# Reordered tail of the expert weight stream, with the interleaved per-expert steps re-timed to match

A Trainium2 kernel in Tile, reviewed for correctness before it was run.

## The reference

~~~python
import math
import jax, jax.numpy as jnp
from jax import lax
import numpy as np
D_MODEL = 1024
BATCH = 1
SEQ = 1024
DEPTH = 1
CHUNK = 64
D_MIX = 2 * D_MODEL
SSD_WIDTH = D_MIX // 2
SSD_HEAD_DIM = 64
SSD_HEADS = SSD_WIDTH // SSD_HEAD_DIM
SSD_GROUPS = 2
SSD_HPG = SSD_HEADS // SSD_GROUPS
SSD_STATE = 128
SSD_CONV = 4
SSD_CONV_CH = SSD_WIDTH + 2 * SSD_GROUPS * SSD_STATE
SC_WIDTH = D_MIX - SSD_WIDTH
SC_GROUP_DIM = 64
SC_GROUPS = SC_WIDTH // SC_GROUP_DIM
SC_CONV = 3
IN_COLS = SSD_WIDTH + SSD_CONV_CH + SSD_HEADS + 3 * SC_WIDTH
N_EXPERT_GROUPS = 4
EXPERTS_PER_GROUP = 8
N_EXPERTS = N_EXPERT_GROUPS * EXPERTS_PER_GROUP
TOP_K_IN_GROUP = 2
D_FF_EXPERT = D_MODEL // 2
EXPERT_BLOCK = 128
EPS = 1e-6
kernel_name = "hymba_ssd_shortconv_hiermoe_layer"
def rmsnorm(x, g):
    xf = x.astype(jnp.float32)
    y = xf * lax.rsqrt(jnp.mean(xf * xf, axis=-1, keepdims=True) + EPS)
    return (y * g.astype(jnp.float32)).astype(x.dtype)
def grouped_rmsnorm(x, g, n_groups):
    shp = x.shape
    xf = x.astype(jnp.float32).reshape(*shp[:-1], n_groups, shp[-1] // n_groups)
    y = xf * lax.rsqrt(jnp.mean(xf * xf, axis=-1, keepdims=True) + EPS)
    return (y.reshape(shp) * g.astype(jnp.float32)).astype(x.dtype)
def causal_depthwise_conv(x, w):
    k = w.shape[0]
    return lax.conv_general_dilated(
        x, w[:, None, :].astype(x.dtype), window_strides=(1,), padding=[(k - 1, 0)],
        dimension_numbers=("NWC", "WIO", "NWC"), feature_group_count=x.shape[-1])
def ssd_chunked_scan(x, dt, a, bmat, cmat):
    bsz, seqlen = x.shape[0], x.shape[1]
    nc = seqlen // CHUNK
    f32 = jnp.float32
    xdt = (x.astype(f32) * dt[..., None]).reshape(bsz, nc, CHUNK, SSD_GROUPS, SSD_HPG, SSD_HEAD_DIM)
    bc = bmat.astype(f32).reshape(bsz, nc, CHUNK, SSD_GROUPS, SSD_STATE)
    cc = cmat.astype(f32).reshape(bsz, nc, CHUNK, SSD_GROUPS, SSD_STATE)
    a_dt = (dt * a.astype(f32)).reshape(bsz, nc, CHUNK, SSD_GROUPS, SSD_HPG)
    ac = jnp.cumsum(a_dt, axis=2).transpose(0, 1, 3, 4, 2)
    seg = ac[..., :, None] - ac[..., None, :]
    causal = jnp.tril(jnp.ones((CHUNK, CHUNK), dtype=bool))
    decay_in = jnp.exp(jnp.where(causal, seg, -jnp.inf))
    cb = jnp.einsum("bclgn,bcsgn->bcgls", cc, bc)
    y_diag = jnp.einsum("bcgls,bcgrls,bcsgrp->bclgrp", cb, decay_in, xdt)
    decay_to_end = jnp.exp(ac[..., -1:] - ac)
    states = jnp.einsum("bclgn,bcgrl,bclgrp->bcgrpn", bc, decay_to_end, xdt)
    chunk_decay = jnp.exp(ac[..., -1])
    def step(carry, inp):
        st, dec = inp
        return carry * dec[..., None, None] + st, carry
    init = jnp.zeros((bsz, SSD_GROUPS, SSD_HPG, SSD_HEAD_DIM, SSD_STATE), f32)
    _, prev = lax.scan(step, init, (jnp.moveaxis(states, 1, 0), jnp.moveaxis(chunk_decay, 1, 0)))
    prev = jnp.moveaxis(prev, 0, 1)
    y_off = jnp.einsum("bclgn,bcgrpn,bcgrl->bclgrp", cc, prev, jnp.exp(ac))
    return (y_diag + y_off).reshape(bsz, seqlen, SSD_HEADS, SSD_HEAD_DIM)
def hybrid_mixer(hn, w_in, ssd_conv_w, ssd_conv_b, dt_bias, a_log, d_skip, ssd_norm,
                 sc_conv_w, sc_norm, w_out):
    bsz, seqlen, _ = hn.shape
    proj = hn @ w_in
    o1 = SSD_WIDTH
    o2 = o1 + SSD_CONV_CH
    o3 = o2 + SSD_HEADS
    o4 = o3 + SC_WIDTH
    o5 = o4 + SC_WIDTH
    z, xbc, dt_raw, sc_b, sc_c, sc_v = jnp.split(proj, [o1, o2, o3, o4, o5], axis=-1)
    xbc = jax.nn.silu(causal_depthwise_conv(xbc, ssd_conv_w) + ssd_conv_b)
    xs, bm, cm = jnp.split(xbc, [SSD_WIDTH, SSD_WIDTH + SSD_GROUPS * SSD_STATE], axis=-1)
    dt = jax.nn.softplus(dt_raw.astype(jnp.float32) + dt_bias.astype(jnp.float32))
    a = -jnp.exp(a_log.astype(jnp.float32))
    xh = xs.reshape(bsz, seqlen, SSD_HEADS, SSD_HEAD_DIM)
    y = ssd_chunked_scan(xh, dt, a,
                         bm.reshape(bsz, seqlen, SSD_GROUPS, SSD_STATE),
                         cm.reshape(bsz, seqlen, SSD_GROUPS, SSD_STATE))
    y = y + d_skip.astype(jnp.float32)[:, None] * xh.astype(jnp.float32)
    y = y.reshape(bsz, seqlen, SSD_WIDTH).astype(hn.dtype)
    ssd_out = grouped_rmsnorm(y * jax.nn.silu(z), ssd_norm, SSD_GROUPS)
    sc = sc_b * causal_depthwise_conv(sc_c * sc_v, sc_conv_w)
    sc_out = grouped_rmsnorm(sc, sc_norm, SC_GROUPS)
    return jnp.concatenate([ssd_out, sc_out], axis=-1) @ w_out
def hierarchical_moe(hn, w_router_group, w_router_expert, w_gate, w_up, w_down):
    bsz, seqlen, d = hn.shape
    tokens = hn.reshape(-1, d)
    n = tokens.shape[0]
    g_logits = (tokens @ w_router_group).astype(jnp.float32)
    g_probs = jax.nn.softmax(g_logits, axis=-1)
    g_idx = jnp.argmax(g_logits, axis=-1)
    g_w = jnp.take_along_axis(g_probs, g_idx[:, None], axis=1)
    e_logits = jnp.einsum("nd,gde->nge", tokens, w_router_expert).astype(jnp.float32)
    e_sel = jnp.take_along_axis(e_logits, g_idx[:, None, None], axis=1)[:, 0]
    top_v, top_i = lax.top_k(e_sel, TOP_K_IN_GROUP)
    gates = g_w * jax.nn.softmax(top_v, axis=-1)
    expert_id = (g_idx[:, None] * EXPERTS_PER_GROUP + top_i).reshape(-1).astype(jnp.int32)
    token_id = jnp.repeat(jnp.arange(n, dtype=jnp.int32), TOP_K_IN_GROUP)
    gate_flat = gates.reshape(-1)
    m = n * TOP_K_IN_GROUP
    order = jnp.argsort(expert_id)
    sorted_e = expert_id[order]
    counts = jnp.bincount(expert_id, length=N_EXPERTS)
    padded_counts = ((counts + EXPERT_BLOCK - 1) // EXPERT_BLOCK) * EXPERT_BLOCK
    padded_end = jnp.cumsum(padded_counts)
    padded_start = padded_end - padded_counts
    start = jnp.cumsum(counts) - counts
    rank = jnp.arange(m, dtype=jnp.int32) - start[sorted_e]
    dest = padded_start[sorted_e] + rank
    p_rows = ((m + N_EXPERTS * EXPERT_BLOCK + EXPERT_BLOCK - 1) // EXPERT_BLOCK) * EXPERT_BLOCK
    n_blocks = p_rows // EXPERT_BLOCK
    row_token = jnp.zeros((p_rows,), jnp.int32).at[dest].set(token_id[order])
    row_gate = jnp.zeros((p_rows,), jnp.float32).at[dest].set(gate_flat[order])
    block_expert = jnp.clip(
        jnp.searchsorted(padded_end, jnp.arange(n_blocks) * EXPERT_BLOCK, side="right"),
        0, N_EXPERTS - 1).astype(jnp.int32)
    xs = tokens[row_token].reshape(n_blocks, EXPERT_BLOCK, d)
    def run_block(args):
        xb, e = args
        return (jax.nn.silu(xb @ w_gate[e]) * (xb @ w_up[e])) @ w_down[e]
    ys = lax.map(run_block, (xs, block_expert)).reshape(p_rows, d)
    out = jnp.zeros((n, d), jnp.float32).at[row_token].add(ys.astype(jnp.float32) * row_gate[:, None])
    return out.reshape(bsz, seqlen, d).astype(hn.dtype)
def setup_inputs(seed: int = 0) -> dict:
    key = jax.random.key(seed)
    ks = jax.random.split(key, 24)
    f32 = jnp.float32
    def nrm(k, shape, scale):
        return jax.random.normal(k, shape, f32) * scale
    x = nrm(ks[0], (BATCH, SEQ, D_MODEL), 1.0)
    norm_mix = 1.0 + nrm(ks[1], (DEPTH, D_MODEL), 0.02)
    w_in = nrm(ks[2], (DEPTH, D_MODEL, IN_COLS), D_MODEL ** -0.5)
    ssd_conv_w = nrm(ks[3], (DEPTH, SSD_CONV, SSD_CONV_CH), SSD_CONV ** -0.5)
    ssd_conv_b = nrm(ks[4], (DEPTH, SSD_CONV_CH), 0.01)
    dt0 = jnp.exp(jax.random.uniform(ks[5], (DEPTH, SSD_HEADS), f32,
                                     minval=math.log(1e-3), maxval=math.log(1e-1)))
    dt_bias = dt0 + jnp.log(-jnp.expm1(-dt0))
    a_log = jnp.log(jax.random.uniform(ks[6], (DEPTH, SSD_HEADS), f32, minval=1.0, maxval=16.0))
    d_skip = 1.0 + nrm(ks[7], (DEPTH, SSD_HEADS), 0.1)
    ssd_norm = 1.0 + nrm(ks[8], (DEPTH, SSD_WIDTH), 0.02)
    sc_conv_w = nrm(ks[9], (DEPTH, SC_CONV, SC_WIDTH), SC_CONV ** -0.5)
    sc_norm = 1.0 + nrm(ks[10], (DEPTH, SC_WIDTH), 0.02)
    w_out = nrm(ks[11], (DEPTH, D_MIX, D_MODEL), D_MIX ** -0.5)
    norm_ffn = 1.0 + nrm(ks[12], (DEPTH, D_MODEL), 0.02)
    w_router_group = nrm(ks[13], (DEPTH, D_MODEL, N_EXPERT_GROUPS), D_MODEL ** -0.5)
    w_router_expert = nrm(ks[14], (DEPTH, N_EXPERT_GROUPS, D_MODEL, EXPERTS_PER_GROUP), D_MODEL ** -0.5)
    w_gate = nrm(ks[15], (DEPTH, N_EXPERTS, D_MODEL, D_FF_EXPERT), D_MODEL ** -0.5)
    w_up = nrm(ks[16], (DEPTH, N_EXPERTS, D_MODEL, D_FF_EXPERT), D_MODEL ** -0.5)
    w_down = nrm(ks[17], (DEPTH, N_EXPERTS, D_FF_EXPERT, D_MODEL), D_FF_EXPERT ** -0.5)
    final_norm = 1.0 + nrm(ks[18], (D_MODEL,), 0.02)
    return {"x": x, "norm_mix": norm_mix, "w_in": w_in, "ssd_conv_w": ssd_conv_w,
            "ssd_conv_b": ssd_conv_b, "dt_bias": dt_bias, "a_log": a_log, "d_skip": d_skip,
            "ssd_norm": ssd_norm, "sc_conv_w": sc_conv_w, "sc_norm": sc_norm, "w_out": w_out,
            "norm_ffn": norm_ffn, "w_router_group": w_router_group,
            "w_router_expert": w_router_expert, "w_gate": w_gate, "w_up": w_up,
            "w_down": w_down, "final_norm": final_norm}
def reference(x, norm_mix, w_in, ssd_conv_w, ssd_conv_b, dt_bias, a_log, d_skip, ssd_norm,
              sc_conv_w, sc_norm, w_out, norm_ffn, w_router_group, w_router_expert,
              w_gate, w_up, w_down, final_norm):
    h = x
    for i in range(DEPTH):
        hn = rmsnorm(h, norm_mix[i])
        h = h + hybrid_mixer(hn, w_in[i], ssd_conv_w[i], ssd_conv_b[i], dt_bias[i], a_log[i],
                             d_skip[i], ssd_norm[i], sc_conv_w[i], sc_norm[i], w_out[i])
        hn = rmsnorm(h, norm_ffn[i])
        h = h + hierarchical_moe(hn, w_router_group[i], w_router_expert[i],
                                 w_gate[i], w_up[i], w_down[i])
    return rmsnorm(h, final_norm)
_drawn_inputs = setup_inputs
def setup_inputs(seed=0):
    import zlib
    import numpy as np
    out = dict(_drawn_inputs(seed))
    spreads = {}
    factors = {'ssd_conv_b': 4.485,
     'ssd_norm': 2.924,
     'sc_norm': 2.709,
     'norm_ffn': 2.813,
     'final_norm': 2.902}
    for name, (base, spread) in spreads.items():
        noise = np.random.default_rng([zlib.crc32(name.encode()), seed]).standard_normal(out[name].shape)
        drawn = base * np.exp(spread * noise) if base else spread * noise
        out[name] = __import__('jax').numpy.asarray(drawn.astype(out[name].dtype))
    for name, factor in factors.items():
        out[name] = (out[name] * factor).astype(out[name].dtype)
    return out
~~~

## The kernel before

This version passed the check below.

Parts that the change does not touch are left out, as marked.

~~~python
from contextlib import ExitStack
import concourse.bass as bass
import concourse.tile as tile
from concourse import mybir
from concourse._compat import with_exitstack
F32 = mybir.dt.float32
FR = mybir.dt.float32r
BF = mybir.dt.bfloat16
I32 = mybir.dt.int32
AF = mybir.ActivationFunctionType
OP = mybir.AluOpType
AX = mybir.AxisListType
P = 128
T = 1024
D = 1024
TB = 512
NT = 4
KD = D // P
H = 16
HP = 64
NE = 32
NG = 4
EG = 8
FF = 512
CAP = 96
CW = 112
NX = T * 2 // CAP
EPS = 1e-6
BIG = 1e30
FAR = 2048.0
@with_exitstack
def layer(ctx: ExitStack, tc: tile.TileContext, x, norm_mix, w_mix, ssd_conv_w, ssd_conv_b, dt_bias,
# ... lines 33 to 36 left out
    cst = ctx.enter_context(tc.tile_pool(name="cst", bufs=1))
    rg = ctx.enter_context(tc.tile_pool(name="rg", bufs=1))
    tk = ctx.enter_context(tc.tile_pool(name="tk", bufs=4))
    ps = ctx.enter_context(tc.tile_pool(name="ps", bufs=1, space=bass.MemoryType.PSUM))
    dr = ctx.enter_context(tc.tile_pool(name="dr", bufs=1, space=bass.MemoryType.DRAM))
    ctx.enter_context(tc.manual_schedule())
    def C(shape, name, dt=F32):
        return cst.tile(shape, dt, name=name)
    def region(tag, shape, dt=F32):
        return rg.tile(shape, dt, name=tag, tag=tag)
    def temp():
        return tk.tile([P, 512], F32, name="tk")
    def junk():
        return tk.tile([P, D], BF, name="junk", tag="tk")
    def acc_bank():
        return ps.tile([P, 512], F32, name="acc", bufs=4)
    def sd_bank():
        return ps.tile([P, 512], F32, name="sd", bufs=3)
    def sm_bank():
        return ps.tile([P, 512], F32, name="sm")
# ... lines 57 to 70 left out
    acT_d = dr.tile([2 * 64, P], F32, name="acT_d")
    rb_d = dr.tile([2 * 16, TB], F32, name="rb_d")
    hg_d = dr.tile([T, D], F32, name="hg_d")
    acc_d = dr.tile([T, D], F32, name="acc_d")
# ... lines 75 to 78 left out
    X = {}
    def load_xT(h, q):
        sp.dma_start(X[h][:, 2 * q:2 * q + 2], xT[h, q].rearrange("p (k t) -> p k t", k=2))
    ROWS = {}
# ... lines 83 to 87 left out
    DTW = {}
# ... lines 89 to 92 left out
    WR = region("WR", [P, 2, 2048])
    W = [region(f"W{i}", [P, 2, 1024], FR) for i in range(4)]
    blocks = []
    UNITS = 30
    for h in range(2):
        n = h * UNITS
        blocks.append(("dt", h, 0, n - 1, 1))
        for kind, js in ([("xbc", range(12))] + [(kind, (2 * p, 2 * p + 1)) for p in range(4) for kind in "cvb"]
                         + [("z", range(8))] + [(kind, range(j0, j0 + 4)) for j0 in (0, 4) for kind in "sd"]):
            for j in js:
                blocks.append((kind, h, j, n, j % 2))
                n += j % 2
    NB = len(blocks)
    HB = NB // 2
# ... lines 107 to 135 left out
    jp = tk.tile([P, P], I32, name="jp", tag="tk")
# ... lines 137 to 157 left out
    S = C([P, D], "S")
# ... lines 159 to 178 left out
    ROOT = g2.rearrange("p (s t) -> p s t", s=2)
# ... lines 180 to 203 left out
    XT, XB, Y, SC, SCT, SST = {}, {}, {}, {}, {}, {}
    TA_IN = ("TA", "TB")
    todo, U = {}, {}
    def at(n, f, *a):
        todo.setdefault(n, []).append((f, a))
    def mm_part(o, b, t, k, start, stop):
        w = W[b % 4].rearrange("p s (k c) -> p s k c", k=KD)
# ... lines 211 to 262 left out
    def dt_soft(h, pt):
# ... lines 264 to 267 left out
        if h == 0:
# ... lines 269 to 271 left out
            tt(dt1, dt1, dt2, OP.add)
        else:
            tt(v64(dt1), pv[:, :, 0:H], b64(dtb), OP.add)
            tt(v64(dt1), v64(dt1), pv[:, :, H:2 * H], OP.add)
# ... lines 276 to 293 left out
    CUM = {}
# ... lines 295 to 310 left out
    def xbc_post(h, i, pt):
# ... lines 312 to 321 left out
        if h == 0:
            dve.tensor_copy(hist[:, i], pt[:, TB - 3:])
        else:
            for s in (1, 2, 3):
                stt(o[:, :s], hist[:, i, 3 - s:], w(3 - s), o[:, :s], OP.mult, OP.add)
        LATE.append(o)
    LATE = []
    def xbc_silu():
# ... lines 330 to 332 left out
    CSB = {}
    def c_post(h, j, pt):
        CSB[j] = temp()
        if h == 0:
            tt(CSB[j], pt, ROOT[:, 1], OP.mult)
        else:
            copy_a(CSB[j], pt)
    def v_post(h, j, pt):
# ... lines 341 to 349 left out
    SQ, SUM = {}, {}
    def parts(t):
        hi, lo = (tk.tile([P, 512], FR, name="part", tag="tk") for _ in range(2))
# ... lines 353 to 364 left out
    RB = {}
    def sc_root(h):
        gs = temp()[0:16, :]
        if h == 0:
            tt(gs, SUM.pop(h)[0:16, :], ROOT[0:16, 1], OP.mult)
            inv_root(gs, gs, 64)
            tt(gs, gs, ROOT[0:16, 0], OP.mult)
        else:
            inv_root(gs, SUM.pop(h)[0:16, :], 64)
        pool.dma_start(rb_d[h * 16:(h + 1) * 16, :].rearrange("(s j) t -> j s t", s=2), gs)
# ... lines 375 to 456 left out
    def z_post(h, j, pt):
        if j % 4 == 3:
            for i in range(NT):
                zs = temp()
                act.activation(zs, pt[i], AF.Silu, scale=1.0 if h else rsx[:, i:i + 1])
                y = Y[h][:, i, j // 4 * 512:(j // 4 + 1) * 512]
                tt(y, y, zs, OP.mult)
# ... lines 464 to 481 left out
    OUT, HT, LG, XR = {}, {}, {}, {}
# ... lines 483 to 504 left out
    def h_turn_last():
        ht = ring(1, KD - 1)
        pt = [sd_bank(), sd_bank()]
        for o, m in zip(pt, (S[:, 0:P], ident)):
            for i in range(NT):
                c = slice(i * P, (i + 1) * P)
                if m is ident:
                    pe.transpose(o[:, c], ht[:, c], ident)
                else:
                    pe.matmul(o[:, c], ht[:, c], m, start=True, stop=True)
        for o, t, d in zip(pt, (ring(0, 0), ring(3, KD - 1)), (hg_d, acc_d)):
# ... lines 516 to 551 left out
    R = {}
# ... lines 553 to 560 left out
    def route_const():
        R["onesb"] = C([P, P], "onesb", BF)
        pool.memset(R["onesb"], 1.0)
        ii = tk.tile([P, P], I32, name="ii", tag="tk")
        pool.iota(ii, pattern=[[1, P]], base=0, channel_multiplier=0)
        R["slot"] = C([P, P], "slot")
        dve.tensor_copy(R["slot"], ii)
        R["rev"] = C([P, NE], "rev")
        dve.tensor_scalar(R["rev"], R["slot"][:, :NE], -1.0, float(NE), op0=OP.mult, op1=OP.add)
        it = C([P, 8], "it", I32)
        pool.iota(it, pattern=[[P, 8]], base=1, channel_multiplier=1)
        R["tok"] = C([P, 8], "tok")
        dve.tensor_copy(R["tok"], it)
        R["E"] = C([P, 8, 2, NE], "E", BF)
        R["M"] = C([P, 8, NE], "M", BF)
        R["M0"] = C([P, NE], "M0", BF)
        R["gate"] = C([P, 8, 2], "gate")
        R["pos"] = C([P, 8, 2], "pos")
        R["tab"] = C([CW, 3, NE], "tab")
        R["idx"] = C([P, NE], "idx", I32)
        pool.memset(R["idx"], int(FAR))
        ip = tk.tile([P, 2, 64], I32, name="ip", tag="tk")
        pool.iota(ip, pattern=[[1, 2], [2, 64]], base=0, channel_multiplier=0)
        R["place"] = C([P, CW], "place", BF)
        dve.tensor_copy(R["place"], ip.rearrange("p a b -> p (a b)")[:, 0:CW])
        pool.memset(R["place"][:, CAP // 2:64], -1.0)
        R["tmp"] = C([P, NT, NE], "tmp")
        R["lem"] = C([P, NT, NE], "lem")
        R["others"] = C([P, NT, NG], "others")
        R["tokv"] = C([P, NT, 2, NE], "tokv", FR)
        R["off"] = C([P, 8], "off")
        dve.tensor_scalar(R["off"], R["tok"], -1.0 - FAR, None, op0=OP.add)
        R["sm"] = C([P, NT, 8], "smalls")
        wr = R["wr"]
        for k in range(KD):
            pool.tensor_scalar(wr[:, k], wr[:, k], PC(108 + k), None, op0=OP.mult)
        R["wr7"] = C([P, 36], "wr7")
        pool.tensor_copy(R["wr7"], wr[:, KD - 1])
    def route_weights():
        wr = R["wr"]
        copy_a(wr2[:, :, 0:36], wr)
        tt(wr2[:, :, 36:72], wr, wr2[:, :, 0:36].bitcast(F32), OP.subtract)
    def one(i):
        return R["sm"][:, :, i:i + 1]
    def first(o, v, n, m, op=OP.is_equal):
        dve.tensor_reduce(m, v, axis=AX.X, op=OP.max)
        t = R["tmp"][:, :, :n]
        tt(t, v, m.to_broadcast([P, NT, n]), OP.is_ge)
        tt(t, t, R["rev"][:, None, :n].to_broadcast([P, NT, n]), OP.mult)
        dve.tensor_reduce(one(7), t, axis=AX.X, op=OP.max)
        tt(o, t, one(7).to_broadcast([P, NT, n]), op)
    def route_choose(h):
        lem = R["lem"]
        others = R["others"]
        first(others, lg[:, :, 0:NG], NG, one(0), OP.is_lt)
        g8 = [P, NT, NG, EG]
        stt(lem.rearrange("p i (g e) -> p i g e", g=NG), others[:, :, :, None].to_broadcast(g8), -BIG,
            lg[:, :, NG:].rearrange("p i (g e) -> p i g e", g=NG), OP.mult, OP.add)
        E = R["E"][:, h * 4:h * 4 + 4]
        first(E[:, :, 0], lem, NE, one(2))
        stt(lem, E[:, :, 0], -1e8 * BIG, lem, OP.mult, OP.add)
        first(E[:, :, 1], lem, NE, one(3))
        tt(R["M"][:, h * 4:h * 4 + 4], E[:, :, 0], E[:, :, 1], OP.add)
    def route_gates(h):
        E = R["E"][:, h * 4:h * 4 + 4]
        ex = R["tmp"][:, :, 0:NG]
        r = rsh[:, h * 4:h * 4 + 4][:, :, None]
        tt(ex, lg[:, :, 0:NG], one(0).to_broadcast([P, NT, NG]), OP.subtract)
        tt(ex, ex, r.to_broadcast([P, NT, NG]), OP.mult)
        tt(one(4), one(3), one(2), OP.subtract)
        tt(one(4), one(4), r, OP.mult)
        act.activation(ex, ex, AF.Exp)
        act.activation(one(4), one(4), AF.Exp)
        dve.tensor_reduce(one(1), ex, axis=AX.X, op=OP.add)
        dve.tensor_scalar(one(5), one(4), 1.0, None, op0=OP.add)
        tt(one(5), one(5), one(1), OP.mult)
        g = R["gate"][:, h * 4:h * 4 + 4]
        dve.reciprocal(g[:, :, 0:1], one(5))
        tt(g[:, :, 1:2], g[:, :, 0:1], one(4), OP.mult)
        for k in range(2):
            v = R["val"][:, :, k]
            tt(v[:, :, 0], E[:, :, k], g[:, :, k:k + 1].to_broadcast([P, NT, NE]), OP.mult)
            tt(v[:, :, 1], E[:, :, k], r.to_broadcast([P, NT, NE]), OP.mult)
    def route_pos_mm(h):
        M = R["M"]
        pt = R["pp"] = sd_bank()
        for i in range(NT):
            o = pt[:, i * NE:(i + 1) * NE]
            if h:
                pe.matmul(o, R["onesb"], R["M0"], start=True, stop=False)
            for q in range(i):
                pe.matmul(o, R["onesb"], M[:, h * 4 + q], start=(not h) and q == 0, stop=False)
            pe.matmul(o, strict, M[:, h * 4 + i], start=(not h) and i == 0, stop=True)
        if not h:
            tt(R["M0"], M[:, 0], M[:, 1], OP.add)
            tt(R["M0"], R["M0"], M[:, 2], OP.add)
            tt(R["M0"], R["M0"], M[:, 3], OP.add)
    def route_pos(h):
        E = R["E"][:, h * 4:h * 4 + 4]
        off = R["off"][:, h * 4:h * 4 + 4]
        for k in range(2):
            tt(R["tokv"][:, :, k], E[:, :, k], off[:, :, None].to_broadcast([P, NT, NE]), OP.mult)
        pt = R.pop("pp")[:, 0:NT * NE].rearrange("p (i e) -> p i e", i=NT)
        R["oh"] = []
        for k in range(2):
            pos = R["pos"][:, h * 4:h * 4 + 4, k:k + 1]
            tt(R["tmp"], E[:, :, k], pt, OP.mult)
            dve.tensor_reduce(pos, R["tmp"], axis=AX.X, op=OP.add)
            o = tk.tile([P, 512], FR, name="oh", tag="tk").rearrange("p (i s) -> p i s", i=NT)[:, :, :CW]
            R["oh"].append(o)
            tt(o, R["place"][:, None, :].to_broadcast([P, NT, CW]), pos.to_broadcast([P, NT, CW]), OP.is_equal)
    def route_tab(h, part):
        pt = R["tp"] = sd_bank()
        n = 0
        for k in range(2):
            for i in range(NT):
                if part:
                    pe.matmul(pt[:CW, 0:2 * NE], R["oh"][k][:, i].bitcast(F32),
                              R["val"][:, i, k].rearrange("p a e -> p (a e)"), start=n == 0, stop=n == 7)
                else:
                    pe.matmul(pt[:CW, 0:NE], R["oh"][k][:, i], R["tokv"][:, i, k], start=n == 0, stop=n == 7)
                n += 1
    def route_tab_out(h, part):
        pt = R.pop("tp")[:CW, 0:(1 + part) * NE].rearrange("p (a e) -> p a e", a=1 + part)
        tab = R["tab"][:, 1:3] if part else R["tab"][:, 0:1]
        if h == 0:
            dve.tensor_copy(tab, pt)
        else:
            tt(tab, tab, pt, OP.add)
    def route_index(a, b):
        stt(R["idx"][:CW, a:b], R["tp"][:CW, a:b], FAR, R["tab"][:, 0, a:b], OP.add, OP.add)
    order = [("g", 0), ("u", 0)]
    for e in range(NE):
        if e + 1 < NE - 1:
            order += [("g", e + 1), ("u", e + 1)]
        order += [("d", e)]
        if e == NE - 2:
            order += [("g", e + 1), ("u", e + 1)]
    HALVES = [("SC", 0), ("SC", 1), ("P1", 0), ("P1", 1), ("N", 0), ("Y", 0), ("Y", 1), ("TA", 0), ("TA", 1), ("TA", 2),
              ("TA", 3), ("WR", 0), ("WR", 1), ("P2", 0), ("P2", 1)]
    NR = len(HALVES)
    raw = {}
    place = {q: q for q in range(NR)}
    LEAD, FALL, Q1, LEAD1, TAGS = 8, 16, 150, 4, ("TA", "WR", "P2", "P1")
    def reuse(q):
        n = len(place)
        lead = max(LEAD, NR - q // FALL) if q < Q1 else LEAD1
        if HALVES[place[q]][0] == "N" or n - q > lead and HALVES[place[q]][0] in TAGS:
            return
        place[n] = place[q]
        load_m(n)
    def raw_half(q):
        tag, i = HALVES[place[q]]
        if tag not in raw:
            raw[tag] = region(tag, [P, {"TA": 8192, "N": 2048}.get(tag, 4096)])
        return raw[tag][:, i * 2048:(i + 1) * 2048]
    def load_m(q):
        if q < 2 * len(order):
            kind, e = order[q // 2]
            src = {"g": w_gate, "u": w_up, "d": w_down}[kind]
            sp.dma_start(raw_half(q), src[e, q % 2])
    def split_hi(c):
        copy_a(W[(NB + c) % 4][:, 0], raw_half(c // 2)[:, c % 2 * 1024:(c % 2 + 1) * 1024])
    def split_lo(c):
        tt(W[(NB + c) % 4][:, 1], raw_half(c // 2)[:, c % 2 * 1024:(c % 2 + 1) * 1024], W[(NB + c) % 4][:, 0].bitcast(F32), OP.subtract)
    def split_m(c):
        if c < 4 * len(order):
            split_hi(c)
            split_lo(c)
            if c % 2:
                reuse(c // 2)
    for h in range(2):
        b0 = h * HB + 1
        at(b0 + 1, dt_turn, h)
        at(b0 + 3, cum_mm, h)
        at(b0 + 4, cum_out, h)
        at(b0 + 37, sc_root, h)
        for u in range(8):
            at(b0 + max(11, 10 + 3 * u), ssd_seg_load, h, u)
            at(b0 + (12 + 3 * u if u else 13), ssd_decay, h, u)
            at(b0 + 13 + 3 * u, ssd_t, h, u)
            at(b0 + 14 + 3 * u, ssd_e, h, u)
            at(b0 + 15 + 3 * u, ssd_m, h, u)
            at(b0 + 16 + 3 * u, ssd_post, h, u)
        at(b0 + 38, silu_ready)
        at(b0 + 41, sc_norm_out, h, (0, 1, 2, 3))
        at(b0 + 41, sc_norm_rest, h, (0, 1))
        at(b0 + 42, sc_norm_out, h, (4, 5))
        at(b0 + 42, sc_norm_rest, h, (2, 3))
        at(b0 + 42, sc_norm_out, h, (6, 7))
        at(b0 + 42, sc_norm_rest, h, (4, 5, 6, 7))
        at(b0 + 44, y_stats, h, 0)
        at(b0 + 44, y_stats, h, 1)
        at(b0 + 44, y_norm, h)
        for n, ks in ((45, (0, 1)), (46, (2, 3, 4)), (47, (5, 6, 7))):
            at(b0 + n, y_out, h, ks)
        at(b0 + 43, o_room, h)
        for j in range(8):
            nd = b0 + 48 + j + (4 if j > 3 else 0)
            at(nd - 1, x_load, h, j)
        if h == 1:
            for q, n in enumerate((44, 44, 45, 46, 51, 47, 49, 55, 56, 57, 57, 58, 58)):
                at(b0 + n, load_m, q)
            at(b0 + 50, h_diag)
        if h == 0:
            at(b0 + 46, lambda: X.__setitem__(1, region("SC", [P, KD, TB])))
            for q in range(4):
                at(b0 + 46, load_xT, 1, q)
            for i in range(NT):
                at(b0 + 5 + i, prep_stats, 1, i)
            at(b0 + 9, prep_root, 1, 0, 4)
            at(b0 + 45, g2_load)
            at(b0 + 51, root_first)
            for k in range(KD):
                at(b0 + 53 + k // 4, x_root, k)
            at(b0 + 56, lambda: XT.__setitem__(1, region(TA_IN[1], [P, 2, KD, TB], FR)))
            for k in range(KD):
                at(b0 + 56 + k // 2, lambda k=k: halves(XT[1], k, X[1][:, k], PC(k)))
            at(b0 + 28, route_load)
            at(b0 + 32, route_const)
            at(b0 + 46, route_weights)
            e0 = b0 + HB + 2
            at(e0 + 1, h_root, 0)
            at(e0 + 2, h_rows, 0)
            at(e0 + 3, h_cols, 0)
            at(e0 + 4, route_choose, 0)
            at(e0 + 6, route_pos_mm, 0)
            at(e0 + 7, route_gates, 0)
            at(e0 + 7, route_pos, 0)
            for part in range(2):
                at(e0 + 10 + part, route_tab, 0, part)
                at(e0 + 10 + part, route_tab_out, 0, part)
    post = {"dt": dt_post, "xbc": xbc_post, "c": c_post, "v": v_post, "b": b_post, "z": z_post, "d": o_post}
    ready = []
    for n in range(NB):
        kind, h, j = blocks[n][:3]
        if n % HB == 0:
            XB[h] = region(TA_IN[1 - h], [P, 12, TB])
        if n % HB == 12:
            p1 = region("P1", [P, 28, P])
            U["seg"] = p1[:, 0:24].rearrange("p (u h) l -> p u h l", u=3)
            U["Bt"], U["CB"] = p1[:, 24:26], p1[:, 26:28]
            p2 = region("P2", [P, 2 * (TB + 2) + 6 * 512])
            U["cv"] = p2[:, 0:2 * (TB + 2)].rearrange("p (j t) -> p j t", j=2)
            U["xw"] = p2[:, 2 * (TB + 2):].rearrange("p (u a c) -> p u a c", u=2, a=3)
            if h == 0:
                pool.memset(U["cv"][:, :, 0:2], 0.0)
            SC[h] = region("SC", [P, KD, TB])
            Y[h] = region("Y", [P, NT, D])
        xbc_silu()
        if n:
            ready.append(last)
            while n != 2 and ready:
                kp, hp, jp_, pp = ready.pop(0)
                if kp in post:
                    post[kp](hp, jp_, pp)
        if kind in ("s", "d"):
            if kind == "s":
                OUT[j] = acc_bank()
            pt = OUT[j] if kind == "s" else OUT.pop(j)
            mm_block(pt, n, SCT[h] if kind == "s" else SST[h], kind == "s", kind == "d")
        elif kind == "z":
            pt = [acc_bank() for i in range(NT)] if j % 4 == 0 else last[3]
            mm_z(pt, n, XT[h], j % 4)
        elif n < 2:
            pt = (DT0, XBC0)[n]
        elif kind == "dt":
            pt = acc_bank()
            for k in range(KD):
                mm_dt(pt, n, XT[h], k)
        else:
            pt = acc_bank()
            mm_block(pt, n, XT[h], True, True)
        if n + 3 < NB and blocks[n + 3][4] == 0:
            load_w(blocks[n + 3][3] + 1)
        if n + 3 < NB:
            split_w(n + 3)
        else:
            split_hi(n + 3 - NB)
            split_lo(n + 3 - NB)
# ... lines 841 to 860 left out
    EB = region("TB", [P, 8192], FR)
    GX = EB[:, 5376:7424].bitcast(F32).rearrange("p (s c) -> p s c", s=2)
# ... lines 863 to 879 left out
    def more_list(pt):
# ... lines 881 to 886 left out
        for d in (1, 2, 4, 8, 16):
            yield dve.tensor_copy(dst[:, :d], src[:, :d])
            yield tt(dst[:, d:], src[:, d:], src[:, :NE - d], OP.add)
            src, dst = dst, (sb if dst is sa else sa)
        R["nb"], R["cum"] = nb, src
        R["nx"] = C([1, 1], "nx", I32)
# ... lines 893 to 905 left out
    def more_block(b):
# ... lines 907 to 909 left out
        lx = tk.tile([P, 512], I32, name="tk", tag="tk")[:, 0:1]
# ... lines 911 to 916 left out
        e_i = tk.tile([P, 512], I32, name="tk", tag="tk")
# ... lines 918 to 938 left out
                dve.tensor_scalar(oh, R["slot"][:, :CAP], q, None, op0=OP.is_equal)
                pe.matmul(pt[:CAP, 0:3], oh, v, start=n == 0, stop=n == 15)
                n += 1
        tab, far = f[:CAP, 70:73], f[:CAP, 73:74]
        dve.tensor_copy(tab, pt[:CAP, 0:3])
        dve.tensor_scalar(far, tab[:, 0:1], 0.0, FAR, op0=OP.is_equal, op1=OP.mult)
        idx = tk.tile([P, 512], I32, name="tk", tag="tk")[:CAP, 0:1]
        stt(idx, tab[:, 0:1], -1.0, far, OP.add, OP.add)
        z = region("W0", [P, 2, D])
        pool.memset(z[:CAP, 0], 0.0)
        pool.indirect_dma_start(out=z[:CAP, 0], out_offset=None, in_=hg_d,
                                in_offset=rows_of(idx),
                                bounds_check=T - 1, oob_is_err=False)
        xt = region("W1", [P, KD, CAP])
        for s in range(2):
            pt = sd_bank()
            for k in range(4):
                q = s * 4 + k
                pe.transpose(pt[:, k * CAP:(k + 1) * CAP], z[:CAP, 0, q * P:(q + 1) * P], ident[:CAP, :CAP])
            copy_a(xt[:, s * 4:s * 4 + 4], pt[:, 0:4 * CAP].rearrange("p (k t) -> p k t", k=4))
        pg, pu = acc_bank(), acc_bank()
        for pt, kind in ((pg, "g"), (pu, "u")):
            for k in range(KD):
                pe.matmul(pt[:CAP], xt[:, k], w[kind][:, k * 512:(k + 1) * 512], start=k == 0, stop=k == KD - 1)
        sg, hid = f[:CAP, 512:1024], f[:CAP, 1024:1536]
        act.activation(sg, pg[:CAP], AF.Silu, scale=tab[:, 2:3])
        stt(hid, pu[:CAP], tab[:, 2:3], sg, OP.mult, OP.mult)
        pt = sd_bank()
        for k in range(4):
            pe.transpose(pt[:, k * CAP:(k + 1) * CAP], hid[:, k * P:(k + 1) * P], ident[:CAP, :CAP])
        ht = f[:, 1536:1536 + 4 * CAP].rearrange("p (k t) -> p k t", k=4)
        copy_a(ht, pt[:, 0:4 * CAP].rearrange("p (k t) -> p k t", k=4))
        for n in range(2):
            pt = acc_bank()
            for k in range(4):
                c = k * 1024 + n * 512
                pe.matmul(pt[:CAP], ht[:, k], w["d"][:, c:c + 512], start=k == 0, stop=k == 3)
            act.activation(z[:CAP, 1, n * 512:(n + 1) * 512], pt[:CAP], AF.Copy, scale=tab[:, 1:2])
        pool.indirect_dma_start(out=acc_d, out_offset=rows_of(idx),
                                in_=z[:CAP, 1], in_offset=None, bounds_check=T - 1, oob_is_err=False,
                                compute_op=OP.add)
        pool.memset(z[:CAP, 0], 0.0)
        pool.indirect_dma_start(out=z[:CAP, 0], out_offset=None, in_=acc_d, in_offset=rows_of(idx),
                                bounds_check=T - 1, oob_is_err=False)
        norm_rows(z[:CAP, 1], z[:CAP, 0], fg()[:CAP], 0)
        pool.indirect_dma_start(out=out, out_offset=rows_of(idx), in_=z[:CAP, 1], in_offset=None,
                                bounds_check=T - 1, oob_is_err=False)
    XTE = [EB[:, i * 1792:(i + 1) * 1792].rearrange("p (s k t) -> p s k t", s=2, k=KD) for i in range(2)]
    HTE = EB[:, 3584:5376].rearrange("p (s e k t) -> p s e k t", s=2, e=2, k=4)
    more = region("N", [P, 2, D])
    YE = [S, g2, more[:, 0], more[:, 1]]
    def gather(e):
        if e < NE:
            pool.indirect_dma_start(
                out=GX[:, e % 2], out_offset=None, in_=hg_d,
                in_offset=rows_of(R["idx"][:, e:e + 1]),
                bounds_check=T - 1, oob_is_err=False)
    def turned(o, pt):
        v = pt[:, 0:4 * CW].rearrange("p (k t) -> p k t", k=4)
        copy_a(o[:, 0], v)
        tt(o[:, 1], v, o[:, 0].bitcast(F32), OP.subtract)
    def tok_trans(e):
        if e < NE:
            g = GX[:CW, e % 2].rearrange("t (k q) -> t k q", k=KD)
            for s in range(2):
                pt = acc_bank()
                for k in range(4):
                    pe.transpose(pt[:, k * CW:(k + 1) * CW], g[:, s * 4 + k], ident[:CW, :CW])
                turned(XTE[e % 2][:, :, s * 4:s * 4 + 4], pt)
    PS, SG, HID = {}, {}, {}
    def mm_gu(c, kind, e):
        r = c % 4
        if r == 0:
            PS[kind, e] = acc_bank()[:CW]
        pt = PS[kind, e]
        w = W[(NB + c) % 4].rearrange("p s (k f) -> p s k f", k=2)
        a = XTE[e % 2]
        for q in range(2):
            k = 2 * r + q
            pe.matmul(pt, a[:, 0, k], w[:, 0, q], start=k == 0, stop=False)
            pe.matmul(pt, a[:, 0, k], w[:, 1, q], start=False, stop=False)
            pe.matmul(pt, a[:, 1, k], w[:, 0, q], start=False, stop=k == KD - 1)
    def mm_d(c, e):
        k = c % 4
        if k == 0:
            PS["d", e] = [sd_bank()[:CW], sd_bank()[:CW]]
        w = W[(NB + c) % 4].rearrange("p s (n f) -> p s n f", n=2)
        a = HTE[:, e % 2]
        for n, pt in enumerate(PS["d", e]):
            pe.matmul(pt, a[:, 0, k], w[:, 0, n], start=k == 0, stop=False)
            pe.matmul(pt, a[:, 0, k], w[:, 1, n], start=False, stop=False)
            pe.matmul(pt, a[:, 1, k], w[:, 0, n], start=False, stop=k == 3)
    def silu_gate(e):
        SG[e] = temp()[:CW]
        act.activation(SG[e], PS.pop(("g", e)), AF.Silu, scale=R["tab"][:, 2, e:e + 1])
    def hidden(e):
        HID[e] = temp()[:CW]
        stt(HID[e], PS.pop(("u", e)), R["tab"][:, 2, e:e + 1], SG.pop(e), OP.mult, OP.mult)
    def hid_trans(e):
        hid = HID.pop(e)
        pt = sm_bank()
        for k in range(4):
            pe.transpose(pt[:, k * CW:(k + 1) * CW], hid[:, k * P:(k + 1) * P], ident[:CW, :CW])
        turned(HTE[:, e % 2], pt)
    def down_out(e):
        y = YE[e % len(YE)]
        if e in (2, 3):
            pool.memset(y[96:P], 0.0)
        for n, pt in enumerate(PS.pop(("d", e))):
            act.activation(y[:CW, n * 512:(n + 1) * 512], pt, AF.Copy, scale=R["tab"][:, 1, e:e + 1])
        pool.indirect_dma_start(
            out=acc_d, out_offset=rows_of(R["idx"][:, e:e + 1]),
            in_=y, in_offset=None, bounds_check=T - 1, oob_is_err=False, compute_op=OP.add)
    gather(0)
    route_index(1, NE)
    R.pop("tp")
    gather(1)
    h_root(1)
    route_gates(1)
    route_tab(1, 1)
    tok_trans(0)
    split_lo(3)
    reuse(1)
    route_tab_out(1, 1)
    gather(2)
    between = {}
    for e in range(NE):
        g, u, d = (4 * order.index((kind, e)) for kind in "gud")
        between.setdefault(g + 4, []).append((silu_gate, e))
        between.setdefault(u + 4, []).append((hidden, e))
        between.setdefault(u + {0: 6, NE - 2: 6, NE - 1: 4}.get(e, 10), []).append((hid_trans, e))
        if e:
            between.setdefault(3 if e == 1 else u - 6, []).append((tok_trans, e))
            between.setdefault(3 if e == 1 else u - 6, []).append((gather, e + 2))
        if e < NE - 1:
            between.setdefault(d + (9 if e < NE - 3 else 4), []).append((down_out, e))
    fin = lambda i: raw["TA"][:, i * D:(i + 1) * D]
    fg = lambda: raw["WR"][:, 0:D]
    zr = lambda: raw["WR"][:, D:2 * D]
    zo = lambda: raw["WR"][:, 2 * D:3 * D]
    LAST = slice(NE - 1, NE)
    def fin_load():
        sp.dma_start(fg(), row_bcast(final_norm, D))
        pool.memset(zr(), 0.0)
        for i in range(8):
            sp.dma_start(fin(i), acc_d[i * P:(i + 1) * P, :])
        pool.indirect_dma_start(out=zr(), out_offset=None, in_=acc_d, in_offset=rows_of(R["idx"][:, LAST]),
                                bounds_check=T - 1, oob_is_err=False)
    def fin_norm(a, b):
        for i in range(a, b):
            act.activation(junk(), fin(i), AF.Square, accum_out=ssx[:, i:i + 1])
            inv_root(rsx[:, i:i + 1], ssx[:, i:i + 1], D)
            stt(fin(i), fin(i), rsx[:, i:i + 1], fg(), OP.mult, OP.mult)
            sp.dma_start(out[i * P:(i + 1) * P, :], fin(i))
    def norm_rows(o, i, g, n):
        m = o.shape[0]
        act.activation(junk()[:m], i, AF.Square, accum_out=ssx[:m, n:n + 1])
        inv_root(rsx[:m, n:n + 1], ssx[:m, n:n + 1], D)
        stt(o, i, rsx[:m, n:n + 1], g, OP.mult, OP.mult)
    def fin_last():
        for n, pt in enumerate(PS.pop(("d", NE - 1))):
            c = slice(n * 512, (n + 1) * 512)
            stt(zr()[:CW, c], pt, R["tab"][:, 1, LAST], zr()[:CW, c], OP.mult, OP.add)
        norm_rows(zo(), zr(), fg(), 8)
    def fin_last_out():
        pool.indirect_dma_start(out=out, out_offset=rows_of(R["idx"][:, LAST]), in_=zo(), in_offset=None,
                                bounds_check=T - 1, oob_is_err=False)
    end = 4 * len(order)
    for c in range(end):
        kind, e = order[c // 4]
        if kind == "d":
            mm_d(c, e)
        else:
            mm_gu(c, kind, e)
        for f, x in between.pop(c + 1, []):
            f(x)
        split_m(c + 4)
        if c == 100:
            steps = more_list(more_count())
        if c >= 100 and c % 3 == 1:
            next(steps, None)
        if c == end - 12:
            fin_load()
        elif c == end - 5:
            act.activation(root, eps, AF.Sqrt)
        elif c == end - 1:
            fin_norm(0, 5)
    assert not between, between
    fin_last()
    fin_norm(5, 8)
    fin_last_out()
    with tc.For_i(0, nc.values_load(R["nx"], min_val=0, max_val=NX), 1) as b:
        more_block(b)
_INS = ["x", "norm_mix", "w_in", "ssd_conv_w", "ssd_conv_b", "dt_bias", "a_log", "d_skip", "ssd_norm",
        "sc_conv_w", "sc_norm", "norm_ffn", "w_router_group", "w_router_expert", "w_gate",
        "w_up", "w_down", "final_norm"]
_OUTS = [((1, T, D), "float32")]
def kernel(**inputs):
    import numpy as np
    import concourse.bacc as bacc
    from concourse.bass_utils import run_bass_kernel_spmd
    nc = bacc.Bacc("TRN2", target_bir_lowering=False, num_devices=1, dynamic_dma_scratch_size=8192)
    arrays, args = {}, []
    for name in _INS:
        a = inputs[name]
        if name == "w_in":
            name, wi, wo = "w_mix", a[0], inputs["w_out"][0]
            def unit(m, k, c):
                return m.reshape(k, P, c).transpose(1, 0, 2).reshape(P, k * c)
            a = [unit(wi[:, 1024 + q * 256:1280 + q * 256], 8, 256) for q in range(6)]
            a += [unit(wi[:, o + q * 256:o + 256 + q * 256], 8, 256) for q in range(4) for o in (3600, 4624, 2576)]
            a += [unit(wi[q % 2 * 512:q % 2 * 512 + 512, q // 2 * 512:q // 2 * 512 + 512], 4, 512) for q in range(4)]
            a += [unit(wo[o:o + 1024, q * 256:q * 256 + 256], 8, 256) for r in (0, 2) for o in (1024, 0) for q in (r, r + 1)]
            a = np.stack(a)
        elif name in ("w_gate", "w_up", "w_down"):
            c = a.shape[3]
            a = a.reshape(NE, 2, 2048 // c, P, c).transpose(0, 1, 3, 2, 4).reshape(NE, 2, P, 2048)
        a = np.ascontiguousarray(a)
        arrays[f"in_{name}_dram"] = a
        args.append(nc.dram_tensor(f"in_{name}_dram", a.shape, mybir.dt.from_np(a.dtype), kind="ExternalInput").ap())
    small = [inputs[n][0].reshape(-1, P) for n in ("norm_mix", "ssd_conv_w", "ssd_conv_b", "ssd_norm", "sc_conv_w",
                                                   "sc_norm", "norm_ffn")]
    small += [np.broadcast_to(inputs[n][0][:, None], (H, P)) for n in ("dt_bias", "a_log", "d_skip")]
    small = np.concatenate(small).T
    dt_w = inputs["w_in"][0][:, 2560:2576].reshape(KD, P, H).transpose(1, 0, 2).reshape(P, KD * H)
    xT = inputs["x"][0].reshape(2, TB, 4, 2, P).transpose(0, 2, 4, 3, 1).reshape(2, 4, P, 2 * TB)
    for name, a in (("xT", xT), ("small", small), ("dt_w", dt_w)):
        a = np.ascontiguousarray(a)
        arrays[f"in_{name}_dram"] = a
        args.append(nc.dram_tensor(f"in_{name}_dram", a.shape, mybir.dt.from_np(a.dtype), kind="ExternalInput").ap())
    for i, (shape, dtype) in enumerate(_OUTS):
        dt = mybir.dt.from_np(np.dtype(dtype))
        args.append(nc.dram_tensor(f"out_{i}_dram", shape, dt, kind="ExternalOutput").ap())
    with tile.TileContext(nc) as tc:
        layer(tc, *args)
    r = run_bass_kernel_spmd(nc, [arrays], core_ids=[0])
    return r.results[0]["out_0_dram"]
~~~

## The change

The change reorders the last gate, up and down blocks of the expert stream to `d29 g30 u30 g31 d30 u31 d31`. The gate product of the last expert then separates the up product of expert 30 from its down product, and the down product of expert 30 separates the two input products of expert 31. This gives the tensor engine work while activations and hidden transposes finish. The offsets in `between` for the hidden transposes, token transposes, gathers and output scatters are adjusted to the new positions.

~~~diff
--- before.py
+++ after.py
@@ -689,14 +689,11 @@
             tt(tab, tab, pt, OP.add)
     def route_index(a, b):
         stt(R["idx"][:CW, a:b], R["tp"][:CW, a:b], FAR, R["tab"][:, 0, a:b], OP.add, OP.add)
     order = [("g", 0), ("u", 0)]
-    for e in range(NE):
-        if e + 1 < NE - 1:
-            order += [("g", e + 1), ("u", e + 1)]
-        order += [("d", e)]
-        if e == NE - 2:
-            order += [("g", e + 1), ("u", e + 1)]
+    for e in range(NE - 3):
+        order += [("g", e + 1), ("u", e + 1), ("d", e)]
+    order += [("d", NE - 3), ("g", NE - 2), ("u", NE - 2), ("g", NE - 1), ("d", NE - 2), ("u", NE - 1), ("d", NE - 1)]
     HALVES = [("SC", 0), ("SC", 1), ("P1", 0), ("P1", 1), ("N", 0), ("Y", 0), ("Y", 1), ("TA", 0), ("TA", 1), ("TA", 2),
               ("TA", 3), ("WR", 0), ("WR", 1), ("P2", 0), ("P2", 1)]
     NR = len(HALVES)
     raw = {}
@@ -1065,14 +1062,14 @@
     for e in range(NE):
         g, u, d = (4 * order.index((kind, e)) for kind in "gud")
         between.setdefault(g + 4, []).append((silu_gate, e))
         between.setdefault(u + 4, []).append((hidden, e))
-        between.setdefault(u + {0: 6, NE - 2: 6, NE - 1: 4}.get(e, 10), []).append((hid_trans, e))
+        between.setdefault(u + {0: 6, NE - 3: 6, NE - 2: 6, NE - 1: 4}.get(e, 10), []).append((hid_trans, e))
         if e:
-            between.setdefault(3 if e == 1 else u - 6, []).append((tok_trans, e))
-            between.setdefault(3 if e == 1 else u - 6, []).append((gather, e + 2))
+            between.setdefault(3 if e == 1 else g - 2, []).append((tok_trans, e))
+            between.setdefault(3 if e == 1 else g - 2, []).append((gather, e + 2))
         if e < NE - 1:
-            between.setdefault(d + (9 if e < NE - 3 else 4), []).append((down_out, e))
+            between.setdefault(d + (9 if e < NE - 4 else 4), []).append((down_out, e))
     fin = lambda i: raw["TA"][:, i * D:(i + 1) * D]
     fg = lambda: raw["WR"][:, 0:D]
     zr = lambda: raw["WR"][:, D:2 * D]
     zo = lambda: raw["WR"][:, 2 * D:3 * D]
~~~

## The check

The check is the build for the chip, then a run in the instruction-level simulator with its race detector on. The run must end, and the outputs must be finite and agree with the reference within bounds. The ways it can end:

A. it passes
B. a data race: two accesses to the same memory (SBUF, PSUM or DRAM) that nothing orders, a PSUM bank conflict among them
C. a semaphore race: a wait that different increments can meet, or an increment or clear that is not ordered with a wait and can change what the wait sees
D. deadlock or hang: instructions wait on each other for ever, whether the build finds the cycle, the simulator stops, or the run times out
E. NaN or inf turns up in an output or on the way
F. wrong values: finite, but they differ from the reference by more than the check allows
G. a read of memory that was never written or still holds another tile's data, or an access out of bounds
H. the build refuses the kernel: no space, an operand or instruction that the hardware rules do not allow, or a check of the builder such as low-precision accumulation
I. the chip stops the program with an error

## The review, before the run

**Positions.** The new list still has 2 + 29·3 + 7 = 96 entries, so `end` stays 384. For e from 1 to 29, g starts at c = 12e−4 and u at 12e. For e up to 28, d starts at 12e+16. The tail is d28=352, d29=356, g30=360, u30=364, g31=368, d30=372, u31=376, d31=380. A `between` key n runs after block n−1.

**Weight ring: safe.** `load_m`, `place`, `reuse` and `W[(NB + c) % 4]` depend only on q or c. Only the weight that fills a given position changes. The `TA` and `WR` halves therefore retire at the same c as before, and `fin_load` may still overwrite them at 372.

**XTE and GX: safe.**
- `tok_trans(30)` at 358 rewrites `XTE[0]`, whose last reader u28 ended at 339.
- `tok_trans(31)` at 366 rewrites `XTE[1]`, whose last reader u29 ended at 351. It runs before g31 at 368. The old `u - 6` would have given 370, so `g - 2` is needed.
- `gather(31)` is keyed at 342, directly after `tok_trans(29)` frees that half of `GX`.

**HTE, SG and HID: safe.**
- `hid_trans` runs at 354, 370 and 380 for experts 29, 30 and 31, each before its down block.
- The earlier readers of the same halves (d27, d28, d29) have finished by then.
- At key 380 `hidden(31)` is appended before `hid_trans(31)`.
- `SG[31]` lives from 372 to 380 and takes one of four `tk` slots. `HID[30]` has already been released by 370.

**PSUM: safe.**
- The four `acc` slots go to `tok_trans(31)` (two), g31 and u31. The previous g30 and u30 tiles are evacuated at 364 and 368, before their slots come round.
- `sd` has three slots and each down block takes two.
- `down_out(28)` is keyed at 356, so it is traced before d29 allocates. `down_out(29)` at 360 precedes d30, and `down_out(30)` at 376 precedes d31.
- The change of `NE - 3` to `NE - 4` is right for the back-to-back d28 and d29. No cyclic wait appears.

**acc_d: the doubtful place.** The writers in the expert stream are the accumulating scatters in `down_out`. The final readers are the loads `sp.dma_start(fin(i), acc_d[i * P:(i + 1) * P, :])` and the gather into `zr()`, both in `fin_load`. That function is still called at `if c == end - 12`, which is c = 372.

In the old order d30 started at 368 and `down_out(30)` had key 372. It ran after c = 371, one block before `fin_load`. All 31 scatters were therefore traced before the reads.

In the new order d30 starts at 372, and `d + 4` puts `down_out(30)` at key 376, after c = 375. `fin_load` runs at the end of c = 372, when only the first of d30's four k-chunks has been issued. The reads of `acc_d` now precede the scatter of expert 30 in program order.

`acc_d` is a pool tile, so the framework orders the accesses as traced. It makes the scatter wait for the loads as a write after read. That gives no race and no hang, but it fixes the wrong order.

`fin_norm` then normalises rows that lack expert 30's gated output. `zr` lacks it too for tokens that use both expert 30 and expert 31. `fin_last` adds only expert 31 from PSUM, so nothing restores the missing term.

Only rows redone in `more_block` read `acc_d` again, and those are the overflow rows. With 2048 assignments over 32 experts, about 64 rows lose one of their two experts. The `norm_ffn` factor of 2.813 makes that term comparable to the residual, so these rows are far outside rounding error. All values stay finite, since `acc_d` was fully written before.

**Least trust:** the unchanged `c == end - 12` beside the moved d30. The call would have to come after key 376.

Chances: A 3%, B 3%, C 0.5%, D 1.5%, E 0.5%, F 90%, G 0.5%, H 0.5%, I 0.5%.

Forecast: F

## The result

The version gave wrong values.

~~~text
output 0 (1, 1024, 1024): relative error 1.408e-01 (under 2e-2 is asked for); farthest at (0, 715, 932): 4.341196060180664 for -7.091814041137695
~~~

## The repair

A later version passed the same check. Against the failing version:

~~~diff
--- before.py
+++ after.py
@@ -1108,19 +1108,19 @@
         else:
             mm_gu(c, kind, e)
         for f, x in between.pop(c + 1, []):
             f(x)
         split_m(c + 4)
         if c == 100:
             steps = more_list(more_count())
         if c >= 100 and c % 3 == 1:
             next(steps, None)
-        if c == end - 12:
+        if c == end - 9:
             fin_load()
         elif c == end - 5:
             act.activation(root, eps, AF.Sqrt)
         elif c == end - 1:
             fin_norm(0, 5)
     assert not between, between
     fin_last()
     fin_norm(5, 8)
     fin_last_out()
~~~

## Why

The fault lies between the changed `order` list and the unchanged line `if c == end - 12:`.

**Positions.** The new list has 2 + 29·3 + 7 = 96 entries, so `end` = 384 and `end - 12` = 372, as before. In the old list the tail was g30=356, u30=360, d29=364, d30=368, g31=372, u31=376, d31=380. In the new list it is d29=356, g30=360, u30=364, g31=368, d30=372, u31=376, d31=380. So the down block of expert 30 moved from 368 to 372.

**Order of events.** `down_out(30)` is stored under `d + 4` and runs when `between.pop(c + 1, [])` meets that key.
- Before the change the key was 372, so it ran at c = 371. `fin_load` followed at c = 372, after all 31 scatters.
- After the change the key is 376, so it runs at c = 375. `fin_load` still runs at c = 372, when only the first of d30's four k-chunks has been issued.

`fin_load` reads `acc_d` in eight loads, `sp.dma_start(fin(i), acc_d[i * P:(i + 1) * P, :])`, and once more by the gather into `zr()`. All of these now stand before the scatter of expert 30, which has `out=acc_d` and `compute_op=OP.add`. Dependencies follow the order of the code. The scatter is therefore a later write that waits for the reads, and the race detector has nothing to report.

**Effect.** `fin_norm` normalises rows of `fin(i)` without expert 30's term. `fin_last` adds only expert 31 to `zr()`, so a token that uses both experts also lacks the term. Only overflow rows redone by `more_block` read `acc_d` after the scatter. The other rows routed to expert 30 stay wrong but finite.

**The message.** On average 2048 / 32 = 64 of 1024 rows use an expert. If the printed error is a ratio of norms, 1.408e-01 over a sixteenth of the rows means about 0.56 on each affected row, which fits a missing expert term. That reading of the error measure is an assumption. The message does not show that row 715 was routed to expert 30.

**The repair.** Its one line makes the condition `if c == end - 9:`, which is c = 375. In that trip the `between` loop comes first and runs key 376, hence `down_out(30)`. `fin_load()` comes later in the same trip. The nine reads are now traced after all 31 scatters and depend on them. This is a cure: the missing addend is in `acc_d` before it is read.

The repaired version passed with every other changed line kept. So the offsets `g - 2`, `NE - 3: 6` and `NE - 4` have nothing to do with the failure. The `TA` and `WR` halves that `fin_load` overwrites are no part of it either: their use goes by q and c alone, and the old order passed with `fin_load` at 372.

The evidence does not settle how many rows were wrong. Leaving `fin_load` at `end - 12` and moving d30 back before g31, to 368, would put the scatter at key 372 again, but `hid_trans(30)` would then also need an earlier key: `u + 6` is 370, inside d30's block. That is not run.

## On a chip

Yes: on a chip the same rows would come out without expert 30's contribution, with no error raised. The instruction order and the waits built from it put the reads of `acc_d` ahead of the scatter. This rests on the code; no chip run is shown.

## The review in hindsight

The review named both the cause and the letter. The deciding step was to compute the `between` key of `down_out(30)` in both orders, 372 and 376, and set each against the trip in which `fin_load` is called. It did this for a line that the change does not touch, `if c == end - 12`. It then asked what the framework does with reads traced before a write, and concluded that the order is fixed and merely wrong. That ruled out a race or a hang.

It also checked that nothing later restores the term: `fin_last` adds only expert 31, and `more_block` rereads only overflow rows. Its stated remedy, a call after key 376, is what the repair does. Its count of 64 rows is an average and not a count for this input; it says "about", and the forecast does not depend on it.

## What to carry to other kernels

When a change reorders a schedule, list every step that is tied to an absolute position and compute old and new positions of the producers it relies on, including lines outside the diff. A consumer traced before its last accumulating producer gets an ordered but incomplete value, so a clean race report proves nothing about it. Here a shift of four positions in one producer was enough to pass a fixed trigger by three.
